# A change to a kernel

A Trainium2 kernel in Tile for eight cores. Each change is traced through the code before it is run; then its result is given, and at the end why.

## The inputs

From the reference program:

~~~python
D_MODEL = 1024
BATCH = 1
SEQ = 2048
DEPTH = 1
MIX_WIDTH = D_MODEL
RWKV_WIDTH = MIX_WIDTH // 2
POOL_WIDTH = MIX_WIDTH - RWKV_WIDTH
HEAD_DIM = 64
RWKV_HEADS = RWKV_WIDTH // HEAD_DIM
DECAY_LORA = 64
AAA_LORA = 64
GATE_LORA = 128
POOL_WINDOWS = (2, 4, 8, 16)
POOL_GROUPS = len(POOL_WINDOWS)
POOL_GROUP_DIM = POOL_WIDTH // POOL_GROUPS
RWKV_COLS = 3 * RWKV_WIDTH + DECAY_LORA + AAA_LORA + GATE_LORA
IN_COLS = RWKV_COLS + POOL_WIDTH
RWKV_SPLITS = (RWKV_WIDTH, 2 * RWKV_WIDTH, 3 * RWKV_WIDTH,
               3 * RWKV_WIDTH + DECAY_LORA, 3 * RWKV_WIDTH + DECAY_LORA + AAA_LORA)
D_FF = 2816
CONV_WIDTH = 3
NORM_EPS = 1e-6
GN_EPS = 64e-5
kernel_name = 'hymba_rwkv7_pool_convffn'
_drawn_inputs = setup_float32
def setup_float32(seed: int = 0) -> dict:
    key = jax.random.key(0)
    ks = jax.random.split(key, 24)
    n = lambda k, s: jax.random.normal(k, s, jnp.float32)
    L = DEPTH
    return {
        'x': n(ks[0], (BATCH, SEQ, D_MODEL)),
        'pre_mix_norm': 1.0 + 0.05 * n(ks[1], (L, D_MODEL)),
        'w_in': n(ks[2], (L, D_MODEL, IN_COLS)) * D_MODEL ** -0.5,
        'mu_shift': jax.random.uniform(ks[3], (L, RWKV_COLS), jnp.float32),
        'w0': -1.0 + 0.5 * n(ks[4], (L, RWKV_WIDTH)),
        'w_decay_up': n(ks[5], (L, DECAY_LORA, RWKV_WIDTH)) * 0.5 * DECAY_LORA ** -0.5,
        'a0': 0.1 * n(ks[6], (L, RWKV_WIDTH)),
        'w_aaa_up': n(ks[7], (L, AAA_LORA, RWKV_WIDTH)) * 0.5 * AAA_LORA ** -0.5,
        'w_gate_up': n(ks[8], (L, GATE_LORA, RWKV_WIDTH)) * GATE_LORA ** -0.5,
        'k_k': 0.85 + 0.05 * n(ks[9], (L, RWKV_WIDTH)),
        'k_a': 1.0 + 0.05 * n(ks[10], (L, RWKV_WIDTH)),
        'r_k': 0.1 * n(ks[11], (L, RWKV_HEADS, HEAD_DIM)),
        'ln_x_w': 1.0 + 0.05 * n(ks[12], (L, RWKV_WIDTH)),
        'ln_x_b': 0.01 * n(ks[13], (L, RWKV_WIDTH)),
        'w_pool': n(ks[14], (L, POOL_GROUPS, POOL_GROUP_DIM, POOL_GROUP_DIM)) * POOL_GROUP_DIM ** -0.5,
        'pool_scale': 1.0 + 0.05 * n(ks[15], (L, POOL_WIDTH)),
        'w_out': n(ks[16], (L, MIX_WIDTH, D_MODEL)) * MIX_WIDTH ** -0.5,
        'post_mix_norm': 1.0 + 0.05 * n(ks[17], (L, D_MODEL)),
        'pre_ffn_norm': 1.0 + 0.05 * n(ks[18], (L, D_MODEL)),
        'w_up': n(ks[19], (L, D_MODEL, 2 * D_FF)) * D_MODEL ** -0.5,
        'conv_w': n(ks[20], (L, CONV_WIDTH, 2 * D_FF)) * CONV_WIDTH ** -0.5,
        'conv_b': 0.01 * n(ks[21], (L, 2 * D_FF)),
        'w_down': n(ks[22], (L, D_FF, D_MODEL)) * D_FF ** -0.5,
        'post_ffn_norm': 1.0 + 0.05 * n(ks[23], (L, D_MODEL)),
    }
def setup_float32(seed=0):
    import zlib
    import numpy as np
    out = dict(_drawn_inputs(seed))
    spreads = {}
    factors = {'k_k': 8.0, 'ln_x_b': 8.0, 'conv_b': 6.668}
    for name, (base, spread) in spreads.items():
        noise = np.random.default_rng([zlib.crc32(name.encode()), seed]).standard_normal(out[name].shape)
        drawn = base * np.exp(spread * noise) if base else spread * noise
        out[name] = jnp.asarray(drawn.astype(out[name].dtype))
    for name, factor in factors.items():
        out[name] = (out[name] * factor).astype(out[name].dtype)
    return out
def setup_inputs():
    return {k: jnp.asarray(v).astype(jnp.bfloat16) for k, v in setup_float32(0).items()}
~~~

## The kernel

This version passes the check below. Parts that the changes do not touch are left out, as marked.

~~~python
import math
import ml_dtypes
import numpy as np
from contextlib import ExitStack
import concourse.bass as bass
from concourse import mybir
BF = mybir.dt.bfloat16
F32 = mybir.dt.float32
I32 = mybir.dt.int32
AF = mybir.ActivationFunctionType
OP = mybir.AluOpType
AX = mybir.AxisListType
GROUPS = [list(range(8))]
DECAY_C = math.exp(-0.5)
WINDOWS = (2, 4, 8, 16)
def input_shard_spec():
    return {}
def _constants():
    p = np.arange(128)[:, None]
    f = np.arange(128)[None, :]
    s = p % 64
    t64 = np.arange(64)[None, :]
    cols = {}
    cols["ident"] = (p == f)
    cols["tri"] = (p // 64 == f // 64) & (p <= f)
    cols["tris"] = (p // 64 == f // 64) & (p < f)
    cols["blkc"] = (p // 64 == np.arange(2)[None, :])
    cols["one"] = (p >= 0) & (f >= 0)
    cols["i64"] = (s == t64)
    cols["cen"] = 1.0 * (p == f) - (p // 64 == f // 64) / 64.0
    cols["ma"] = (s < t64)
    cols["mr"] = (s <= t64)
    cols["l0"] = (s // 2 == t64 // 2) & (s <= t64)
    for i in range(1, 6):
        m = 1 << i
        cols["n%d" % i] = ((s // (2 * m) == t64 // (2 * m)) & (s % (2 * m) >= m) & (t64 % (2 * m) < m)) | (s == t64)
    for g, w in enumerate(WINDOWS):
        cols["band%d" % g] = 1.0 * ((p <= f) & (p > f - w)) - w * (p == f)
        t16 = np.arange(16)[None, :]
        cols["prev%d" % g] = (p - 128 > t16 - w)
        cols["halo%d" % g] = (p < 16) & (p - 16 > t16 - w)
    off, parts, at = {}, [], 0
    for k, v in cols.items():
        v = np.broadcast_to(np.asarray(v, dtype=np.float32), (128, v.shape[1]))
        off[k] = (at, at + v.shape[1])
        at += v.shape[1]
        parts.append(v)
    cb = np.concatenate(parts, axis=1).astype(ml_dtypes.bfloat16)
    tab = np.zeros((8, 128, 80), np.float32)
    for c in range(8):
        for g, w in enumerate(WINDOWS):
            cnt = np.minimum(256 * c + np.arange(16) + 1, w)
# ... lines 53 to 56 left out
    for c in range(8):
        for g, w in enumerate(WINDOWS):
            cnt = np.minimum(256 * c + np.arange(128) + 1, w)
            band0[c, :, g, :] = 1.0 * ((p <= f) & (p > f - w)) - cnt[None, :] * (p == f)
    return cb, off, tab.reshape(1024, 80), band0.reshape(1024, 512).astype(ml_dtypes.bfloat16)
def kernel(tc, ins, outs):
    nc = tc.nc
    V, A, G, PE = nc.vector, nc.scalar, nc.gpsimd, nc.tensor
    mm = PE.matmul
# ... lines 66 to 68 left out
    band_d = nc.inline_tensor(band_np)
    pid_s = nc.sync.partition_id()
    pid_v = nc.vector.partition_id()
    x_d = ins["x"]
    top = ExitStack()
    cst = top.enter_context(tc.sbuf_pool(name="cst", bufs=1))
    wbig = top.enter_context(tc.sbuf_pool(name="wbig", bufs=1))
    sA = ExitStack()
    tA = sA.enter_context(tc.sbuf_pool(name="tA", bufs=1))
    sW = ExitStack()
    t1 = sW.enter_context(tc.sbuf_pool(name="win", bufs=1, side="right"))
    ps = top.enter_context(tc.psum_pool(name="ps", bufs=4))
    ph = top.enter_context(tc.psum_pool(name="ph", bufs=4))
    def bank(shape, dt=F32):
        return ps.tile(shape, dt, name="bk", tag="bk")
    def hold(shape, dt=F32):
        return ph.tile(shape, dt, name="hd", tag="hd")
    vd = cst.tile([128, 48], F32, name="vd")
    V.memset(vd[:, 32:33], -0.5)
    wz = t1.tile([128, 512], BF, name="wz")
    V.memset(wz[:], 0.0)
    pw = ph.tile([128, 512], F32, name="hd", tag="hd")
    hn = t1.tile([128, 3, 1024], BF, name="hn")
    scr = t1.tile([128, 2, 1024], BF, name="scr")
    xh = t1.tile([16, 1024], BF, name="xh")
    xt = cst.tile([128, 2, 1024], BF, name="xt")
    cb = cst.tile([128, cb_np.shape[1]], BF, name="cb")
    tab = cst.tile([128, 80], F32, name="tab")
    nc.sync.dma_start(out=xt[:, 0, :], in_=x_d[0, bass.ds(pid_s * 256, 128), :])
    nc.sync.dma_start(out=xt[:, 1, :], in_=x_d[0, bass.ds(pid_s * 256 + 128, 128), :])
    nc.sync.dma_start(out=xh[:], in_=x_d[0, bass.ds((pid_s * 256 + 2032) % 2048, 16), :])
    nc.scalar.dma_start(out=cb[:, 0:128], in_=cb_d[:, 0:128])
    def C(k):
        return cb[:, off[k][0]:off[k][1]]
    ident = C("ident")
    place = [("pre_mix_norm", 8), ("mu_shift", 14), ("a0", 4), ("k_k", 4), ("k_a", 4), ("r_k", 4), ("pool_scale", 4),
             ("pre_ffn_norm", 8)]
    nv = sum(n for _, n in place)
    vec = t1.tile([nv, 128], BF, name="vec")
    vo, at = {}, 0
    for i, (k, n) in enumerate(place):
        vo[k] = at
        ap = ins[k]
        ap = ap[:, :].rearrange("o (r c) -> (o r) c", c=128) if k != "r_k" else ap[0, :, :].rearrange("(r h) c -> r (h c)", h=2)
        (nc.gpsimd if i % 2 else nc.scalar).dma_start(out=vec[at:at + n, :], in_=ap)
        at += n
    A.activation(vd[:, 40:41], vd[:, 32:33], AF.Exp)
    nc.sync.dma_start(out=tab[:], in_=tab_d[bass.ds(pid_s * 128, 128), :])
    wi = ins["w_in"]
    wt = {}
    def load_in(k, c0, n, pool):
        wt[k] = pool.tile([128, 8, n], BF, name="win_" + k)
        nc.sync.dma_start(out=wt[k][:], in_=wi[0, :, c0:c0 + n].rearrange("(k p) f -> p k f", p=128))
    wd = t1.tile([128, 512], BF, name="wd")
    w0t = t1.tile([1, 512], BF, name="w0t")
    load_in("l", 1536, 256, t1)
    nc.scalar.dma_start(out=cb[:, 128:], in_=cb_d[:, 128:])
    nc.gpsimd.dma_start(out=wd[0:64, :], in_=ins["w_decay_up"][0, :, :])
    nc.gpsimd.dma_start(out=wd[64:128, :], in_=ins["w_aaa_up"][0, :, :])
    nc.gpsimd.dma_start(out=w0t[:], in_=ins["w0"][:, :])
    load_in("k", 512, 512, t1)
    load_in("v", 1024, 512, t1)
    load_in("r", 0, 512, tA)
    load_in("p", 1792, 512, tA)
    wg = cst.tile([128, 512], BF, name="wg")
    wpl = cst.tile([128, 4, 128], BF, name="wpl")
    rows = cst.tile([128, 2, 512], BF, name="rows")
    grow = cst.tile([128, 2, 1024], BF, name="grow")
    band0 = tA.tile([128, 4, 128], BF, name="band0")
    nc.sync.dma_start(out=wg[:], in_=ins["w_gate_up"][0, :, :])
    nc.sync.dma_start(out=wpl[:], in_=ins["w_pool"][0, :, :, :].rearrange("g c d -> c g d"))
    nc.sync.dma_start(out=band0[:].rearrange("p g t -> p (g t)"), in_=band_d[bass.ds(pid_s * 128, 128), :])
    for i, k in enumerate(("ln_x_w", "ln_x_b")):
        nc.sync.dma_start(out=rows[:, i, :], in_=ins[k][:, :].broadcast_to([128, 512]))
    wo = wbig.tile([128, 8, 1024], BF, name="wo")
    nc.sync.dma_start(out=wo[:], in_=ins["w_out"][0, :, :].rearrange("(k p) f -> p k f", p=128))
    for i, k in enumerate(("post_mix_norm", "post_ffn_norm")):
        nc.sync.dma_start(out=grow[:, i, :], in_=ins[k][:, :].broadcast_to([128, 1024]))
    cvec = cst.tile([88, 2, 128], BF, name="cvec")
    for i, src in enumerate((ins["conv_w"][0, 2, :], ins["conv_w"][0, 1, :], ins["conv_w"][0, 0, :], ins["conv_b"][0, :])):
        nc.sync.dma_start(out=cvec[44 * (i % 2):44 * (i % 2) + 44, i // 2, :], in_=src.rearrange("(r c) -> r c", c=128))
    wu = []
    def load_up(i, dst):
        pair = []
        for half in range(2):
            t = dst(half)
            c0 = half * 2816 + 256 * i
            nc.sync.dma_start(out=t, in_=ins["w_up"][0, :, c0:c0 + 256].rearrange("(k p) f -> p k f", p=128))
            pair.append(t)
        wu.append(pair)
    wuA = wbig.tile([128, 4, 8, 256], BF, name="wuA")
    NPRE = 5
    for i in range(NPRE):
        if i < 2:
            load_up(i, lambda half: wuA[:, 2 * i + half, :, :])
        else:
            load_up(i, lambda half: wbig.tile([128, 8, 256], BF, name="wu%d_%d" % (i, half))[:])
    vc = cst.tile([128, nv], F32, name="vc")
    cvc = cst.tile([128, 2, 88], F32, name="cvc")
    omu, ha0, cka, hka = vd[:, 0:14], vd[:, 16:20], vd[:, 20:24], vd[:, 24:28]
    def col(k, i=0):
        return vc[:, vo[k] + i:vo[k] + i + 1]
    def rsqrt(out, x, n, pool, between=()):
        ti = pool.tile([128, n], I32, name="rs_i", bufs=2)
        t = pool.tile([128, n], F32, name="rs_t", bufs=2)
        y = pool.tile([128, n], F32, name="rs_y", bufs=2)
        V.tensor_scalar(ti[:], x.bitcast(I32), 1, None, OP.logical_shift_right)
        between = list(between)
        V.tensor_scalar(ti[:], ti[:], -1.0, float(0x5f3759df), OP.mult, OP.add)
        cur = ti[:].bitcast(F32)
        for last in (False, True):
            V.tensor_tensor(t[:], cur, cur, OP.mult)
            if between:
                between.pop(0)()
            V.scalar_tensor_tensor(t[:], t[:], -0.5, x, OP.mult, OP.mult)
            if between:
                between.pop(0)()
            V.scalar_tensor_tensor(out if last else y[:], t[:], 1.5, cur, OP.add, OP.mult)
            cur = y[:]
    st = cst.tile([128, 3, 4], F32, name="st")
    hT = tA.tile([128, 8, 272], BF, name="hT")
    ALL = {mybir.EngineType.PE, mybir.EngineType.Activation, mybir.EngineType.DVE, mybir.EngineType.Pool}
    order = ExitStack()
    order.enter_context(tc.manual_schedule(engines=ALL))
    def warm(n):
        for _ in range(n):
            mm(pw[:], lhsT=wz[:, 0:128], rhs=wz[:], start=True, stop=True)
    def sumsq(eng, src, n, dst, k):
        if eng is A:
            A.activation(scr[:n, 0, 0:k], src, AF.Square, accum_out=dst)
        else:
            V.scalar_tensor_tensor(scr[:n, 1, 0:k], src, 1.0, src, OP.mult, OP.mult, accum_out=dst)
    warm(10)
    pt = bank([128, nv], BF)
    PE.transpose(pt[:], vec[:], ident[:nv, :nv])
    warm(5)
# ... lines 205 to 211 left out
    for t in range(3):
        n = 128 if t < 2 else 16
        G.tensor_scalar(st[:n, t, 2:3], st[:n, t, 0:1], st[:n, t, 1:2], 1024e-6, OP.add, OP.add)
        G.tensor_tensor(st[:n, t, 3:4], st[:n, t, 2:3], vd[:n, 32:33], OP.pow)
    G.tensor_tensor(st[:16, 2, 3:4], st[:16, 2, 3:4], tab[:16, 64:65], OP.mult)
    for t in range(2):
        V.tensor_scalar(hn[:, t, :], xt[:, t, :], st[:, t, 3:4], 32.0, OP.mult, OP.mult)
    for t in range(2):
        for kq in range(2):
            pt = bank([128, 4, 128], BF)
            for k4 in range(4):
                PE.transpose(pt[:, k4, :], hn[:, t, 512 * kq + 128 * k4:512 * kq + 128 * k4 + 128], ident)
            o = hT[:, 4 * kq:4 * kq + 4, 16 + 128 * t:144 + 128 * t]
            nd = 4 - 4 * kq + 2 * kq * t
            if nd:
                V.tensor_tensor(o[:, 0:nd, :], pt[:, 0:nd, :], gcol[:, 4 * kq:4 * kq + nd].unsqueeze(2).broadcast_to([128, nd, 128]), OP.mult)
            for k4 in range(nd, 4):
                A.mul(o[:, k4, :], pt[:, k4, :], gcol[:, 4 * kq + k4:4 * kq + k4 + 1])
        warm(2)
        if t == 0:
            V.tensor_scalar(hn[:16, 2, :], xh[:], st[:16, 2, 3:4], 32.0, OP.mult, OP.mult)
    pt = bank([128, 8, 16], BF)
    for k in range(8):
        PE.transpose(pt[:, k, :], hn[:16, 2, 128 * k:128 * k + 128], ident[:16, :16])
    warm(2)
    V.tensor_tensor(hT[:, :, 0:16], pt[:], gcol.unsqueeze(2).broadcast_to([128, 8, 16]), OP.mult)
    V.tensor_scalar(omu, vc[:, vo["mu_shift"]:vo["mu_shift"] + 14], -1.0, 1.0, OP.mult, OP.add)
    V.tensor_scalar(ha0, vc[:, vo["a0"]:vo["a0"] + 4], 0.5, None, OP.mult)
    turn = [0]
    def proj(w, c, lo):
        turn[0] += 1
        pt = (hold if turn[0] % 2 else bank)([128, 272 - lo])
        for k in range(8):
            mm(pt[:], lhsT=w[:, k, 128 * c:128 * c + 128], rhs=hT[:, k, lo:272], start=(k == 0), stop=(k == 7))
        return pt
    def mix(pt, mi, out, pool=tA):
        tmp = pool.tile([128, 256], F32, name="mixt", bufs=3)
        A.mul(tmp[:], pt[:, 1:257], omu[:, mi:mi + 1])
        V.scalar_tensor_tensor(out, pt[:, 0:256], col("mu_shift", mi), tmp[:], OP.mult, OP.add)
    lo32 = t1.tile([128, 2, 256], F32, name="lo32")
    lora = t1.tile([128, 256], BF, name="lora")
    sg = tA.tile([128, 256], BF, name="sg")
    kb = t1.tile([128, 4, 256], BF, name="kb")
    kk = t1.tile([128, 4, 256], BF, name="kk")
    sq = t1.tile([128, 4, 256], BF, name="sq")
    lwb = t1.tile([128, 2, 512], BF, name="lwb")
    al = t1.tile([128, 4, 256], BF, name="al")
    eL = tA.tile([128, 4, 256], BF, name="eL")
    eM = t1.tile([128, 4, 256], BF, name="eM")
    eN = t1.tile([128, 4, 256], BF, name="eN")
    aN = t1.tile([128, 4, 256], BF, name="aN")
    ri = t1.tile([128, 4, 256], BF, name="ri")
    vb = tA.tile([128, 4, 256], BF, name="vb")
    km = tA.tile([128, 4, 256], BF, name="km")
    AR = tA.tile([128, 4, 2, 256], BF, name="AR")
    bt = tA.tile([128, 4, 256], BF, name="bt")
    kt = tA.tile([128, 4, 256], BF, name="kt")
    hq = t1.tile([128, 16], F32, name="hq")
    hr = t1.tile([128, 16], F32, name="hr")
    hb = t1.tile([128, 16, 64], BF, name="hb")
    def a4(x):
        return x.rearrange("p b (c t) -> p (b c) t", t=64)
    def kblock(b):
        mix(proj(wt["k"], b, 15), 4 + b, kb[:, b, :])
        V.tensor_scalar(kk[:, b, :], kb[:, b, :], col("k_k", b), -1.0, OP.mult, OP.mult)
        (G if b < 3 else V).tensor_tensor(sq[:, b, :], kk[:, b, :], kk[:, b, :], OP.mult)
    def alpha(b):
        pa = bank([128, 256])
        mm(pa[:], lhsT=wd[64:128, 128 * b:128 * b + 128], rhs=lora[64:128, :], start=True, stop=True)
        A.activation(al[:, b, :], pa[:], AF.Tanh, bias=ha0[:, b:b + 1], scale=0.5)
# ... lines 282 to 286 left out
    kblock(2)
    pzs = [bank([128, 512]), bank([128, 512])]
    for pz in pzs:
        mm(pz[:], lhsT=C("one")[0:1, :], rhs=w0t[:], start=True, stop=False)
    for t, pz in enumerate(pzs):
        mm(pz[:], lhsT=lora[0:64, 128 * t:128 * t + 128], rhs=wd[0:64, :], start=False, stop=True)
        lw = t1.tile([128, 512], F32, name="lw")
        A.activation(lw[:], pz[:], AF.Tanh, scale=0.5)
        V.tensor_scalar(lwb[:, t, :], lw[:], -0.5 * DECAY_C, -0.5 * DECAY_C, OP.mult, OP.add)
    kblock(3)
    alpha(0)
    alpha(1)
    pq = bank([128, 2, 8])
    for b in range(3):
        for t in range(2):
# ... lines 302 to 345 left out
    def mix_mul(pt, mi):
        tmps[mi] = tA.tile([128, 256], F32, name="mixt", bufs=3)
        A.mul(tmps[mi][:], pt[:, 1:257], omu[:, mi:mi + 1])
    def mix_add(pt, mi, out):
        V.scalar_tensor_tensor(out, pt[:, 0:256], col("mu_shift", mi), tmps[mi][:], OP.mult, OP.add)
# ... lines 351 to 361 left out
    AT = tA.tile([128, 2, 2, 8, 64], BF, name="AT")
    AI, TT = AT[:, 0, :, :, :], AT[:, 1, :, :, :]
    TN = tA.tile([128, 2, 8, 64], BF, name="TN")
    btd = tA.tile([128, 4, 256], BF, name="btd")
    ktd = tA.tile([128, 4, 256], BF, name="ktd")
    DG = tA.tile([128, 16, 64], BF, name="DG")
    i64 = C("i64")
    dec = a4(eL[:])[:, :, 63:64].broadcast_to([128, 16, 64])
    def wide(k):
        return C(k).unsqueeze(1).broadcast_to([128, 8, 64])
    def units():
        for u in range(8):
            for c2 in range(2):
                yield u, slice(64 * c2, 64 * c2 + 64)
# ... lines 376 to 386 left out
        V.tensor_tensor(AI[:, j, :, :], AI[:, j, :, :], wide("i64"), OP.add)
# ... lines 388 to 400 left out
    def level(i, slot_a=(), post=()):
        gs = []
        for j in range(2):
# ... lines 404 to 406 left out
            g = tA.tile([128, 8, 64], BF, name="gs", bufs=3)
# ... lines 408 to 432 left out
    sB = ExitStack()
    tB = sB.enter_context(tc.sbuf_pool(name="tB", bufs=1, side="right", reuse_waits="tile"))
    RHS = tB.tile([128, 2, 8, 128], BF, name="RHS", tag="s1")
    Bk = tB.tile([128, 2, 512], BF, name="Bk", tag="s4")
    Kk = tB.tile([128, 2, 512], BF, name="Kk")
    Vk = tB.tile([128, 2, 512], BF, name="Vk")
    Vu = tA.tile([128, 2, 512], BF, name="Vu")
    Gka = tB.tile([128, 2, 8, 64], BF, name="Gka")
    Gkr = tB.tile([128, 2, 8, 64], BF, name="Gkr")
    Gbr = tB.tile([128, 2, 8, 64], BF, name="Gbr")
    held = {}
    def p_gka(j):
        held["gka", j] = pg = bank([128, 8, 64])
        r = slice(64 * j, 64 * j + 64)
        for t in range(2):
            for b in range(4):
                for c2 in range(2):
                    tok = slice(128 * t + 64 * c2, 128 * t + 64 * c2 + 64)
                    mm(pg[64 * c2:64 * c2 + 64, 4 * t + b, :], lhsT=kt[r, b, tok], rhs=AR[r, b, 0, tok], start=True, stop=True)
    def p_tr(name, src, t):
        held[name, t] = pt = bank([128, 512], BF)
        for b in range(4):
            PE.transpose(pt[:, 128 * b:128 * b + 128], src[:, b, 128 * t:128 * t + 128], ident)
    def p_cen(t):
        held["cen", t] = pt = bank([128, 512])
        for b in range(4):
            mm(pt[:, 128 * b:128 * b + 128], lhsT=vb[:, b, 128 * t:128 * t + 128], rhs=C("cen"), start=True, stop=True)
    def p_akv(t):
        held["akv", t] = pv = bank([128, 8, 64])
        for h in range(8):
            b, j = h // 2, h % 2
            for c2 in range(2):
                r = slice(64 * c2, 64 * c2 + 64)
                mm(pv[r, h, :], lhsT=Gka[r, j, 4 * t + b, :], rhs=Vk[r, t, 64 * h:64 * h + 64], start=True, stop=True)
    def e_gka(j):
        V.tensor_tensor(Gka[:, j, :, :], held["gka", j][:], wide("ma"), OP.mult)
    def e_cp(name, dst, t, eng=None):
        src = held[name, t][:]
        (eng or A.copy)(dst, src.rearrange("p (h v) -> p h v", v=64) if len(dst.shape) == 3 and len(src.shape) == 2 else src)
    L = lambda f, *a: (lambda: f(*a))
# ... lines 473 to 481 left out
    def fill(n):
        for _ in range(n):
            if side:
                side.pop(0)()
    rb = tA.tile([128, 4, 256], BF, name="rb")
    rk = tA.tile([128, 4, 256], BF, name="rk")
    rp = {}
    def r_piece(b, part):
        if part == 0:
            rp[b] = bank([128, 257])
        for k in range(4 * part, 4 * part + 4):
            mm(rp[b][:], lhsT=wt["r"][:, k, 128 * b:128 * b + 128], rhs=hT[:, k, 15:272], start=(k == 0), stop=(k == 7))
    def r_post(b):
        mix_mul(rp[b], b)
        mix_add(rp[b], b, rb[:, b, :])
        V.tensor_tensor(AR[:, b, 1, :], rb[:, b, :], eL[:, b, :], OP.mult)
        A.mul(rk[:, b, :], rb[:, b, :], col("r_k", b))
    side = [L(r_piece, 0, 0), L(r_piece, 0, 1), L(r_piece, 1, 0), L(r_piece, 1, 1), L(r_post, 0),
            L(r_piece, 2, 0), L(r_piece, 2, 1), L(r_post, 1), L(r_piece, 3, 0), L(r_piece, 3, 1), L(r_post, 2), L(r_post, 3)]
    UW = tB.tile([128, 2, 8, 128], BF, name="UW", tag="s2")
    NM = tB.tile([128, 4, 4, 128], BF, name="NM")
    MN = tB.tile([128, 4, 2, 4, 64], BF, name="MN", tag="s5")
    for t in range(2):
        for hh in range(2):
            pu = hold([128, 4, 128])
            for h4 in range(4):
                h = 4 * hh + h4
                b, j = h // 2, h % 2
                for c2 in range(2):
                    r = slice(64 * c2, 64 * c2 + 64)
                    mm(pu[r, h4, :], lhsT=TT[r, j, 4 * t + b, :], rhs=RHS[r, t, h, :], start=True, stop=True)
            (V.tensor_copy if hh else A.copy)(UW[:, t, 4 * hh:4 * hh + 4, :], pu[:])
        e_cp("ktd", Kk[:, t, :], t)
        fill(2)
        for c2 in range(2):
            c = 2 * t + c2
            r = slice(64 * c2, 64 * c2 + 64)
            p1 = hold([128, 512])
            for b in range(4):
                for j in range(2):
                    h = 2 * b + j
                    o = slice(64 * j, 64 * j + 64)
                    hs = slice(64 * h, 64 * h + 64)
                    if c == 0:
                        q = p1[o, 128 * b:128 * b + 128]
                        mm(q, lhsT=Bk[r, t, hs], rhs=UW[r, t, h, :], start=True, stop=False)
                        mm(q[:, 0:64], lhsT=Kk[r, t, hs], rhs=Vk[r, t, hs], start=False, stop=True)
                    else:
                        qm, qn = p1[o, 64 * b:64 * b + 64], p1[o, 256 + 64 * b:256 + 64 * b + 64]
                        mm(qm, lhsT=UW[r, t, h, 64:128], rhs=Bk[r, t, hs], start=True, stop=True)
# ... lines 532 to 534 left out
            if c == 0:
                q = p1[:].rearrange("p (b k) -> p b k", b=4)
                A.copy(NM[:, 0, :, 0:64], q[:, :, 0:64])
                V.tensor_tensor(NM[:, 0, :, 64:128], q[:, :, 64:128], dg, OP.add)
            else:
                q = p1[:].rearrange("p (a b k) -> p a b k", a=2, b=4)
                V.tensor_tensor(MN[:, c, 0, :, :], q[:, 0, :, :], dg, OP.add)
                A.copy(MN[:, c, 1, :, :], q[:, 1, :, :])
        fill(1)
    for c in range(1, 4):
        for hb_ in range(2):
            pc = hold([128, 2, 128])
            for b2 in range(2):
                b = 2 * hb_ + b2
                for j in range(2):
                    o = slice(64 * j, 64 * j + 64)
                    mm(pc[o, b2, :], lhsT=MN[o, c, 0, b, :], rhs=NM[o, c - 1, b, :], start=True, stop=False)
                    mm(pc[o, b2, 0:64], lhsT=i64[o, :], rhs=MN[o, c, 1, b, :], start=False, stop=True)
            (A.copy if hb_ else V.tensor_copy)(NM[:, c, 2 * hb_:2 * hb_ + 2, :], pc[:])
        if c < 3:
            fill(1)
    MX = tB.tile([128, 3, 4, 64], BF, name="MX")
    snd = tB.tile([128, 2, 4, 64], BF, name="snd")
    rcv = tB.tile([128, 8, 2, 4, 64], BF, name="rcv", tag="s3")
    def prodT(c):
        pm = bank([128, 4, 64])
        for b in range(4):
            for j in range(2):
                o = slice(64 * j, 64 * j + 64)
                prev = NM[o, max(c - 1, 0), b, 64:128]
                mm(pm[o, b, :], lhsT=prev, rhs=MN[o, c, 0, b, :] if c else i64[o, :], start=True, stop=True)
        return pm
    A.copy(snd[:, 0, :, :], prodT(3)[:])
    V.tensor_copy(snd[:, 1, :, :], NM[:, 3, :, 0:64])
    with tc.collective(replica_groups=GROUPS, shared_outs=[rcv[:]], sems=1) as cc:
        (recv,) = cc.sems
        inc = cc.remote_dma_broadcast_einops(
            rcv[:].rearrange("p r a b k -> p r (a b k)"), snd[:].rearrange("p a b k -> p (a b k)"),
            remote_sem=recv, repeat="R p f -> S p R f")
        cc.wait_inc(recv, inc, acquire=[rcv[:]])
    order.close()
    fill(99)
    for t in range(2):
        p_tr("vu", vb, t)
        e_cp("vu", Vu[:, t, :], t)
    for j in range(2):
        r = slice(64 * j, 64 * j + 64)
        for src, dst in ((bt, Gbr), (kt, Gkr)):
            pg = bank([128, 8, 64])
            for t in range(2):
                for b in range(4):
                    for c2 in range(2):
                        tok = slice(128 * t + 64 * c2, 128 * t + 64 * c2 + 64)
                        mm(pg[64 * c2:64 * c2 + 64, 4 * t + b, :], lhsT=src[r, b, tok], rhs=AR[r, b, 1, tok], start=True, stop=True)
            if dst is Gbr:
                V.tensor_tensor(dst[:, j, :, :], pg[:], wide("mr"), OP.mult)
            else:
                A.copy(dst[:, j, :, :], pg[:])
                G.tensor_tensor(dst[:, j, :, :], dst[:, j, :, :], wide("mr"), OP.mult)
    G.tensor_tensor(rk[:], rk[:], km[:], OP.mult)
    QT = tB.tile([128, 2, 2, 4, 64], BF, name="QT")
    def qt(c2):
        r = slice(64 * c2, 64 * c2 + 64)
        pq = bank([128, 8, 64])
        for t in range(2):
            for b in range(4):
                for j in range(2):
                    h = 2 * b + j
                    mm(pq[64 * j:64 * j + 64, 4 * t + b, :], lhsT=UW[r, t, h, 64:128],
                       rhs=Gbr[r, j, 4 * t + b, :], start=True, stop=True)
        for t in range(2):
            tok = slice(128 * t + 64 * c2, 128 * t + 64 * c2 + 64)
            V.tensor_tensor(QT[:, c2, t, :, :], pq[:, 4 * t:4 * t + 4, :], AR[:, :, 1, tok], OP.add)
    pY = [hold([128, 2, 4, 64]), hold([128, 2, 4, 64])]
    def yloc(t):
        for h in range(8):
            b, j = h // 2, h % 2
            for c2 in range(2):
                r = slice(64 * c2, 64 * c2 + 64)
                mm(pY[j][r, t, b, :], lhsT=Gbr[r, j, 4 * t + b, :], rhs=UW[r, t, h, 0:64], start=(t == 0 and b == 0), stop=False)
                mm(pY[j][r, t, b, :], lhsT=Gkr[r, j, 4 * t + b, :], rhs=Vk[r, t, 64 * h:64 * h + 64], start=False, stop=False)
    wgt = tB.tile([128, 2, 512], BF, name="wgt")
    zg = tB.tile([128, 2, 512], BF, name="zg")
    def gates(t):
        pb = bank([128, 8])
        for b in range(4):
            mm(pb[:, 2 * b:2 * b + 2], lhsT=rk[:, b, 128 * t:128 * t + 128], rhs=C("blkc"), start=True, stop=True)
        bo = tB.tile([128, 8], F32, name="bo", bufs=2)
        A.copy(bo[:], pb[:])
        pg = bank([128, 512])
        mm(pg[:], lhsT=sg[:, 128 * t:128 * t + 128], rhs=wg[:], start=True, stop=True)
        gt = tB.tile([128, 512], BF, name="gt", bufs=2)
        A.copy(gt[:], pg[:])
        G.tensor_tensor(wgt[:, t, :], gt[:], rows[:, 0, :], OP.mult)
        G.tensor_tensor(zg[:, t, :].rearrange("p (h v) -> p h v", v=64), Vu[:, t, :].rearrange("p (h v) -> p h v", v=64),
                        bo[:].unsqueeze(2).broadcast_to([128, 8, 64]), OP.mult)
        G.tensor_tensor(zg[:, t, :], zg[:, t, :], rows[:, 1, :], OP.add)
        G.tensor_tensor(zg[:, t, :], zg[:, t, :], gt[:], OP.mult)
    upt = tB.tile([128, 2, 512], BF, name="upt", tag="s4")
    uph = tB.tile([16, 512], BF, name="uph")
    pp = {}
    def p_piece(t, part):
        lo, n, dst = ((16, 128, upt[:, 0, :]), (144, 128, upt[:, 1, :]), (0, 16, uph[:]))[t]
        if part == 0:
            pp[t] = bank([128, 512])
        for k in range(2 * part, 2 * part + 2):
            mm(pp[t][:n, :], lhsT=hT[:, k, lo:lo + n], rhs=wt["p"][:, k, :], start=(k == 0), stop=(k == 7))
        if part == 3:
            A.copy(dst, pp[t][:n, :])
    def mxc(c):
        A.copy(MX[:, c, :, :], prodT(c)[:])
# ... lines 646 to 648 left out
    SA = tB.tile([128, 8, 4, 64], BF, name="SA")
    SC = tB.tile([128, 4, 4, 64], BF, name="SC")
# ... lines 651 to 653 left out
    for i in range(1, 7):
        for hb_ in range(2):
            pc = ps.tile([128, 2, 64], F32, name="bk", tag="bk")
            bs = slice(2 * hb_, 2 * hb_ + 2)
            for b2 in range(2):
                b = 2 * hb_ + b2
                for j in range(2):
                    o = slice(64 * j, 64 * j + 64)
                    prev = rcv[o, 0, 1, b, :] if i == 1 else SA[o, i, b, :]
                    mm(pc[o, b2, :], lhsT=rcv[o, i, 0, b, :], rhs=prev, start=True, stop=True)
            V.tensor_tensor(SA[:, i + 1, bs, :], pc[:], rcv[:, i, 1, bs, :], OP.add)
        V.scalar_tensor_tensor(SC[:, 0, :, :], SA[:, i + 1, :, :], tab[:, 73 + i:74 + i], SC[:, 0, :, :], OP.mult, OP.add)
        fill(2 if i < 6 else 0)
    for c in (2, 1, 0):
        pc = bank([128, 4, 64])
        for b in range(4):
            for j in range(2):
                o = slice(64 * j, 64 * j + 64)
                mm(pc[o, b, :], lhsT=MX[o, c, b, :], rhs=SC[o, 0, b, :], start=True, stop=True)
        V.tensor_tensor(SC[:, c + 1, :, :], pc[:], NM[:, c, :, 0:64], OP.add)
    pd = tB.tile([128, 4, 256], BF, name="pd")
    ym = tA.tile([128, 8, 256], BF, name="ym")
    def pool_all():
        fill(99)
        for g in range(4):
            gs_ = slice(128 * g, 128 * g + 128)
            pt = bank([128, 256])
            mm(pt[:, 0:128], lhsT=upt[:, 0, gs_], rhs=band0[:, g, :], start=True, stop=False)
            mm(pt[:, 0:16], lhsT=uph[:, gs_], rhs=C("halo%d" % g)[0:16, :], start=False, stop=True)
# ... lines 683 to 686 left out
        for g in range(4):
            pt = bank([128, 256])
            mm(pt[:], lhsT=wpl[:, g, :], rhs=pd[:, g, :], start=True, stop=True)
            A.mul(ym[:, 4 + g, :], pt[:], col("pool_scale", g))
    x2 = cst.tile([128, 2, 1024], BF, name="x2")
    h2 = tB.tile([128, 2, 1024], BF, name="h2", tag="s1")
    h2T = cst.tile([128, 8, 258], BF, name="h2T")
    hal = cst.tile([128, 9, 16], BF, name="hal")
    hs = cst.tile([128, 16], BF, name="hs")
    V.memset(hal[:, 0, :], 0.0)
    scr2 = tB.tile([128, 1024], BF, name="scr2")
    yb = tB.tile([128, 2, 512], BF, name="yb")
    yw = tB.tile([128, 2, 8, 64], F32, name="yw", tag="s2")
    ysq = tB.tile([128, 2, 2, 4, 64], F32, name="ysq", tag="s5")
    gst = tB.tile([128, 3, 2, 8], F32, name="gst")
    ss = tB.tile([128, 2, 8], F32, name="ss")
    pos = {}
    for t in (1, 0):
        for h in range(8):
            b, j = h // 2, h % 2
            o = slice(64 * j, 64 * j + 64)
            for c2 in range(2):
                mm(pY[j][64 * c2:64 * c2 + 64, t, b, :], lhsT=QT[o, c2, t, b, :], rhs=SC[o, 2 * t + c2, b, :], start=False, stop=(t == 0 and b == 3))
    def gnorm():
        def hv(x, j):
            return x.rearrange("p t (b j v) -> p t b j v", j=2, v=64)[:, :, :, j, :]
        for j in range(2):
            A.activation(ysq[:, j, :, :, :], pY[j][:], AF.Square)
        for j in range(2):
            V.reduce_sum(gst[:, 0, :, :].rearrange("p t (b j) -> p t b j", j=2)[:, :, :, j], ysq[:, j, :, :, :], axis=AX.X)
        V.tensor_scalar(gst[:, 1, :, :], gst[:, 0, :, :], 1.0 / 64, 64e-5, OP.mult, OP.add)
        rsqrt(gst[:, 2, :, :].rearrange("p t h -> p (t h)"), gst[:, 1, :, :].rearrange("p t h -> p (t h)"), 16, tB)
        for t in (1, 0):
# ... lines 720 to 723 left out
        for t in (1, 0):
            V.tensor_tensor(yb[:, t, :].rearrange("p (h v) -> p h v", v=64), yw[:, t, :, :],
                            gst[:, 2, t, :].unsqueeze(2).broadcast_to([128, 8, 64]), OP.mult)
            V.tensor_tensor(yb[:, t, :], yb[:, t, :], zg[:, t, :], OP.add)
    def wout(t, ks):
        for n in range(2):
            if (t, n) not in pos:
                pos[t, n] = hold([128, 512])
            for k in ks:
                mm(pos[t, n][:], lhsT=ym[:, k, 128 * t:128 * t + 128], rhs=wo[:, k, 512 * n:512 * n + 512], start=(k == 4), stop=(k == 3))
    def ytr(t):
        pt = bank([128, 512], BF)
        for b in range(4):
            PE.transpose(pt[:, 128 * b:128 * b + 128], yb[:, t, 128 * b:128 * b + 128], ident)
        A.copy(ym[:, 0:4, 128 * t:128 * t + 128], pt[:].rearrange("p (b t) -> p b t", b=4))
    def rstd(dst, s0, s1):
        G.tensor_scalar(dst, s0, s1, 1.0 / 1024, OP.add, OP.mult)
        G.tensor_scalar(dst, dst, 1e-6, None, OP.add)
        G.tensor_tensor(dst, dst, vd[:, 32:33], OP.pow)
    xg = tB.tile([128, 2, 1024], F32, name="xg", tag="s3")
    def norm1(t):
        s_ = ss[:, t, :]
        for n in range(2):
            s = slice(512 * n, 512 * n + 512)
            A.activation(scr2[:, s], pos[t, n][:], AF.Square, accum_out=s_[:, n:n + 1])
            V.tensor_tensor(xg[:, t, s], pos[t, n][:], grow[:, 0, s], OP.mult)
        rstd(s_[:, 2:3], s_[:, 0:1], s_[:, 1:2])
        for n in range(2):
            s = slice(512 * n, 512 * n + 512)
            V.scalar_tensor_tensor(x2[:, t, s], xg[:, t, s], s_[:, 2:3], xt[:, t, s], OP.mult, OP.add)
            A.activation(scr2[:, s], x2[:, t, s], AF.Square, accum_out=s_[:, 4 + n:5 + n])
    def norm2(t):
        s_ = ss[:, t, :]
        rstd(s_[:, 6:7], s_[:, 4:5], s_[:, 5:6])
        V.tensor_scalar(h2[:, t, :], x2[:, t, :], s_[:, 6:7], None, OP.mult)
        gcol2 = vc[:, vo["pre_ffn_norm"]:vo["pre_ffn_norm"] + 8]
        for kq in range(2):
            pt = bank([128, 4, 128], BF)
            for k4 in range(4):
                PE.transpose(pt[:, k4, :], h2[:, t, 512 * kq + 128 * k4:512 * kq + 128 * k4 + 128], ident)
            o = h2T[:, 4 * kq:4 * kq + 4, 2 + 128 * t:130 + 128 * t]
            if kq == 0:
                V.tensor_tensor(o, pt[:], gcol2[:, 0:4].unsqueeze(2).broadcast_to([128, 4, 128]), OP.mult)
            else:
                for k4 in range(4):
                    A.mul(o[:, k4, :], pt[:, k4, :], gcol2[:, 4 + k4:5 + k4])
    def halo():
        V.tensor_copy(hs[:].rearrange("p (k t) -> p k t", t=2), h2T[:, :, 256:258])
        with tc.collective(replica_groups=GROUPS, shared_outs=[hal[:, 1:9, :]], sems=1) as cc:
            (recv,) = cc.sems
            inc = cc.remote_dma_broadcast_einops(hal[:, 1:9, :], hs[:], remote_sem=recv, repeat="R p f -> S p R f")
            cc.wait_inc(recv, inc, acquire=[hal[:, 1:9, :]])
    gnorm()
    pool_all()
    wout(1, (4, 5, 6, 7))
    ytr(1)
    wout(1, (0, 1, 2, 3))
    norm1(1)
    wout(0, (4, 5, 6, 7))
    ytr(0)
    wout(0, (0, 1, 2, 3))
    norm2(1)
    halo()
    norm1(0)
    norm2(0)
    pt = bank([128, 2, 128], BF)
    for i in range(2):
        PE.transpose(pt[:, i, 0:88], cvec[:, i, :], ident[:88, :88])
    V.tensor_copy(cvc[:], pt[:, :, 0:88])
    V.tensor_copy(h2T[:, :, 0:2], hal[:, bass.ds(pid_v, 1), :].rearrange("p o (k t) -> p (o k) t", t=2))
    sB.close()
    sA.close()
    fp = top.enter_context(tc.sbuf_pool(name="ffn", bufs=1, side="right", reuse_waits="tile"))
    fa = top.enter_context(tc.sbuf_pool(name="ffa", bufs=1))
    wdn = []
    for i in range(11):
        if i >= 2 and i < 8:
            load_up(i + 3, lambda half: fp.tile([128, 8, 256], BF, name="wu%d_%d" % (i + 3, half))[:])
        t = fp.tile([128, 2, 1024], BF, name="wdn%d" % i)
        nc.sync.dma_start(out=t[:], in_=ins["w_down"][0, 256 * i:256 * i + 256, :].rearrange("(k p) f -> p k f", p=128))
        wdn.append(t)
    act = fa.tile([128, 22, 256], BF, name="act")
    ev = [wbig.tile([128, 8, 1024], BF, name="ev0", tag="wo"), wbig.tile([128, 8, 1024], BF, name="ev1", tag="wuA")]
    dn = {}
    for n in range(2):
        dn[0, n] = hold([128, 512])
    def down(j, t):
        for n in range(2):
            mm(dn[t, n][:], lhsT=act[:, j, 128 * t:128 * t + 128], rhs=wdn[j // 2][:, j % 2, 512 * n:512 * n + 512],
               start=(j == 0), stop=(j == 21))
    def w_c(tap, i):
        return (cvc[:, 0, i:i + 1], cvc[:, 0, 44 + i:45 + i], cvc[:, 1, i:i + 1], cvc[:, 1, 44 + i:45 + i])[tap]
    for j in range(22):
        cv = []
        for half in range(2):
            pu = bank([128, 258])
            for k in range(8):
                mm(pu[:], lhsT=wu[j // 2][half][:, k, 128 * (j % 2):128 * (j % 2) + 128], rhs=h2T[:, k, :], start=(k == 0), stop=(k == 7))
            i = 22 * half + j
            c0 = fa.tile([128, 256], F32, name="c0", bufs=4)
            A.activation(c0[:], pu[:, 2:258], AF.Identity, bias=w_c(3, i), scale=w_c(0, i))
            V.scalar_tensor_tensor(c0[:], pu[:, 1:257], w_c(1, i), c0[:], OP.mult, OP.add)
            c1 = fa.tile([128, 256], BF if half else F32, name="c1_%d" % half, bufs=3)
            V.scalar_tensor_tensor(c1[:], pu[:, 0:256], w_c(2, i), c0[:], OP.mult, OP.add)
            cv.append(c1)
        ge = fa.tile([128, 256], BF, name="ge", bufs=3)
        A.activation(ge[:], cv[0][:], AF.Gelu_apprx_tanh)
        V.tensor_tensor(act[:, j, :], ge[:], cv[1][:], OP.mult)
        if j > 1:
            down(j - 2, 0)
    down(20, 0)
    down(21, 0)
    scr3 = fa.tile([128, 512], BF, name="scr3", bufs=2)
    def finish(t):
        ss = fa.tile([128, 8], F32, name="sf", bufs=2)
        fo = fa.tile([128, 1024], BF, name="fo", bufs=2)
        for n in range(2):
            A.activation(scr3[:], dn[t, n][:], AF.Square, accum_out=ss[:, n:n + 1])
        V.tensor_tensor(ss[:, 2:3], ss[:, 0:1], ss[:, 1:2], OP.add)
        V.tensor_scalar(ss[:, 2:3], ss[:, 2:3], 1.0 / 1024, 1e-6, OP.mult, OP.add)
        G.tensor_tensor(ss[:, 3:4], ss[:, 2:3], vd[:, 32:33], OP.pow)
        for n in range(2):
            s = slice(512 * n, 512 * n + 512)
            V.scalar_tensor_tensor(fo[:, s], dn[t, n][:], ss[:, 3:4], grow[:, 1, s], OP.mult, OP.mult)
        V.tensor_tensor(fo[:], fo[:], x2[:, t, :], OP.add)
        with tc.collective(replica_groups=GROUPS, shared_outs=[ev[t][:]], sems=1) as cc:
            (recv,) = cc.sems
            inc = cc.remote_dma_broadcast_einops(ev[t][:], fo[:], remote_sem=recv, repeat="R p f -> S p R f")
            cc.wait_inc(recv, inc, acquire=[ev[t][:]])
        nc.sync.dma_start(out=outs[0][0, :, :].rearrange("(r t p) f -> p t r f", r=8, t=2)[:, t, :, :], in_=ev[t][:])
    finish(0)
    for n in range(2):
        dn[1, n] = hold([128, 512])
    for j in range(22):
        down(j, 1)
    finish(1)
    top.close()
~~~

## The check

Each version is built for the chip and then run in the instruction-level simulator with its race detector on. The run must end, and the outputs must be finite and agree with the reference within bounds. A version can fail by a data race, a semaphore race, a deadlock, NaN or inf, wrong values, a read of memory that it has not written, or a refusal by the build. The simulator fills memory that was never written with NaN and refuses most reads of bytes that still belong to an earlier tile. Tile gives a tile its slot at its first write; tiles of one tag take their slots in the order in which the code first writes them, while other ready work may be reordered; a deadlock over slots is found when the kernel is built.

## Change 1, to the kernel above

~~~diff
--- before.py
+++ after.py
@@ -4,6 +4,7 @@
 from contextlib import ExitStack
 import concourse.bass as bass
 from concourse import mybir
+from concourse.replica_groups import get_cc_xor_peer_info
 BF = mybir.dt.bfloat16
 F32 = mybir.dt.float32
 I32 = mybir.dt.int32
@@ -803,7 +804,19 @@
         nc.sync.dma_start(out=t[:], in_=ins["w_down"][0, 256 * i:256 * i + 256, :].rearrange("(k p) f -> p k f", p=128))
         wdn.append(t)
     act = fa.tile([128, 22, 256], BF, name="act")
-    ev = [wbig.tile([128, 8, 1024], BF, name="ev0", tag="wo"), wbig.tile([128, 8, 1024], BF, name="ev1", tag="wuA")]
+    ev0 = wbig.tile([128, 8, 1024], BF, name="ev0", tag="wo")
+    ev1 = wbig.tile([128, 2, 8, 512], BF, name="ev1", tag="wuA")
+    x2r = fa.tile([128, 2, 512], BF, name="x2r")
+    grow2 = fa.tile([128, 512], BF, name="grow2")
+    for n in range(2):
+        for q in range(2):
+            nc.sync.dma_start(out=x2r[64 * n:64 * n + 64, q, :], in_=x2[64 * q:64 * q + 64, 1, 512 * n:512 * n + 512])
+        nc.sync.dma_start(out=grow2[64 * n:64 * n + 64, :], in_=ins["post_ffn_norm"][:, 512 * n:512 * n + 512].broadcast_to([64, 512]))
+    fold = fa.tile([128, 128], F32, name="fold")
+    for n in range(2):
+        V.tensor_copy(fold[:, 64 * n:64 * n + 64], C("i64"))
+    last = ExitStack()
+    cc = last.enter_context(tc.collective(replica_groups=GROUPS, shared_outs=[ev0[:], ev1[:]], sems=3))
     dn = {}
     for n in range(2):
         dn[0, n] = hold([128, 512])
@@ -833,28 +846,62 @@
             down(j - 2, 0)
     down(20, 0)
     down(21, 0)
-    scr3 = fa.tile([128, 512], BF, name="scr3", bufs=2)
-    def finish(t):
-        ss = fa.tile([128, 8], F32, name="sf", bufs=2)
-        fo = fa.tile([128, 1024], BF, name="fo", bufs=2)
-        for n in range(2):
-            A.activation(scr3[:], dn[t, n][:], AF.Square, accum_out=ss[:, n:n + 1])
-        V.tensor_tensor(ss[:, 2:3], ss[:, 0:1], ss[:, 1:2], OP.add)
-        V.tensor_scalar(ss[:, 2:3], ss[:, 2:3], 1.0 / 1024, 1e-6, OP.mult, OP.add)
-        G.tensor_tensor(ss[:, 3:4], ss[:, 2:3], vd[:, 32:33], OP.pow)
-        for n in range(2):
-            s = slice(512 * n, 512 * n + 512)
-            V.scalar_tensor_tensor(fo[:, s], dn[t, n][:], ss[:, 3:4], grow[:, 1, s], OP.mult, OP.mult)
-        V.tensor_tensor(fo[:], fo[:], x2[:, t, :], OP.add)
-        with tc.collective(replica_groups=GROUPS, shared_outs=[ev[t][:]], sems=1) as cc:
-            (recv,) = cc.sems
-            inc = cc.remote_dma_broadcast_einops(ev[t][:], fo[:], remote_sem=recv, repeat="R p f -> S p R f")
-            cc.wait_inc(recv, inc, acquire=[ev[t][:]])
-        nc.sync.dma_start(out=outs[0][0, :, :].rearrange("(r t p) f -> p t r f", r=8, t=2)[:, t, :, :], in_=ev[t][:])
-    finish(0)
+    def deliver(sem, own, slots, store):
+        for arm in tc.SwitchCoreId([mybir.EngineType.Pool]):
+            rank = arm.logical % 8
+            def to_root(r):
+                return get_cc_xor_peer_info(arm.logical - rank + r, r, node_id_4=arm.node_id_4)
+            if rank:
+                to = to_root(rank)
+                cc.remote_dma(slots[:, rank, :], own, remote_sem=sem, pid=to.peer_pid, routing_id=to.peer_routing_id,
+                              dma_engine_mask=to.peer_dma_mask)
+            else:
+                cc.wait_entry_barrier(synchronizes=[slots])
+                cc.wait_inc(sem, sum(to_root(r).peer_dma_mask.bit_count() for r in range(1, 8)), acquire=[slots])
+        with tc.If(pid_s == 0):
+            store()
+    out_r = outs[0][0, :, :].rearrange("(r t p) f -> p t r f", r=8, t=2)
+    fo = fa.tile([128, 1024], BF, name="fo")
+    sf = fa.tile([128, 3, 8], F32, name="sf")
+    scr3 = fa.tile([128, 512], BF, name="scr3")
+    xg3 = fa.tile([128, 2, 512], F32, name="xg3")
+    def root(dst, src):
+        V.tensor_scalar(dst, src, 1.0 / 1024, 1e-6, OP.mult, OP.add)
+        G.tensor_tensor(dst, dst, vd[:, 32:33], OP.pow)
     for n in range(2):
-        dn[1, n] = hold([128, 512])
-    for j in range(22):
-        down(j, 1)
-    finish(1)
+        A.activation(scr3[:], dn[0, n][:], AF.Square, accum_out=sf[:, 0, n:n + 1])
+    V.tensor_tensor(sf[:, 0, 2:3], sf[:, 0, 0:1], sf[:, 0, 1:2], OP.add)
+    root(sf[:, 0, 3:4], sf[:, 0, 2:3])
+    for n in range(2):
+        s = slice(512 * n, 512 * n + 512)
+        V.scalar_tensor_tensor(fo[:, s], dn[0, n][:], sf[:, 0, 3:4], grow[:, 1, s], OP.mult, OP.mult)
+    V.tensor_tensor(fo[:], fo[:], x2[:, 0, :], OP.add)
+    def store0():
+        nc.sync.dma_start(out=out_r[:, 0, 0, :], in_=fo[:])
+        nc.sync.dma_start(out=out_r[:, 0, 1:8, :], in_=ev0[:, 1:8, :])
+    deliver(cc.sems[0], fo[:], ev0[:], store0)
+    def finish(q):
+        d = dl[q]
+        A.activation(scr3[:], d[:], AF.Square, accum_out=sf[:, 1 + q, 0:1])
+        V.tensor_tensor(xg3[:, q, :], d[:], grow2[:], OP.mult)
+        pt = bank([128, 1])
+        mm(pt[:], lhsT=fold[:], rhs=sf[:, 1 + q, 0:1], start=True, stop=True)
+        root(sf[:, 1 + q, 3:4], pt[:])
+        fq = fa.tile([128, 512], BF, name="fq%d" % q)
+        V.scalar_tensor_tensor(fq[:], xg3[:, q, :], sf[:, 1 + q, 3:4], x2r[:, q, :], OP.mult, OP.add)
+        def store():
+            for n in range(2):
+                h = slice(64 * n, 64 * n + 64)
+                to = out_r[64 * q:64 * q + 64, 1, :, 512 * n:512 * n + 512]
+                nc.sync.dma_start(out=to[:, 0, :], in_=fq[h, :])
+                nc.sync.dma_start(out=to[:, 1:8, :], in_=ev1[h, q, 1:8, :])
+        deliver(cc.sems[1 + q], fq[:], ev1[:, q, :, :], store)
+    dl = [hold([128, 512]), hold([128, 512])]
+    for q in range(2):
+        for j in range(22):
+            for n in range(2):
+                mm(dl[q][64 * n:64 * n + 64, :], lhsT=act[:, j, 128 + 64 * q:192 + 64 * q],
+                   rhs=wdn[j // 2][:, j % 2, 512 * n:512 * n + 512], start=(j == 0), stop=(j == 21))
+        finish(q)
+    last.close()
     top.close()
~~~

### Trace

1. The hunks, in order.
   - Import: `get_cc_xor_peer_info`.
   - Buffers: `ev0` keeps tag "wo"; `ev1` becomes [128, 2, 8, 512] on tag "wuA". New in `fa`: `x2r`, `grow2`, `fold`. One collective with three semaphores opens before the FFN loop.
   - Tail: `scr3`, `fo` and `sf` shrink; `xg3`, `fq0` and `fq1` appear. `dn[1, n]` becomes `dl[0]`, `dl[1]` on tag "hd". `deliver` replaces the broadcasts, with stores only under `tc.If(pid_s == 0)`.

2. `ev1` size. 2·8·512·2 = 16384 bytes per partition; `wuA` is 4·8·256·2 = 16384. The tag does not grow, and "wo" still holds 8·1024·2 = 16384.

3. Is there room? The final layout in bytes, padded to 32:
   - `cst`: 192 + 4096 + 3744 (`cb`, 1858 columns) + 320 + 1024 + 1024 + 2048 + 4096 + 512 + 224 (`vc`, 50 columns) + 704 + 64 + 4096 + 4128 + 288 + 32 = 26592.
   - `wbig`: 16384·2 + 6·4096 = 57344.
   - `fp`: twelve `wu` tiles 49152 plus eleven `wdn` tiles 45056 = 94208.
   - `fa`: `act` 11264, `x2r` 2048, `grow2` 1024, `fold` 512, `c0` 4096, `c1_0` 3072, `c1_1` 1536, `ge` 1536, `fo` 2048, `sf` 96, `scr3` 1024, `xg3` 4096, `fq` 2·1024 = 34400.
   - Total 212544. The Trainium skill's SBUF page gives 224 KiB less 16 KiB of descriptor scratch, about 208 KiB. That leaves about 300 bytes. A left-out line that made another `cst` tile could spend this; the printed tiles fit.

4. Does opening the collective early let peers overwrite live weights? `shared_outs=[ev0[:], ev1[:]]` comes before the loop, and `wuA` is read by `wu[j // 2]` for j = 0..3 after it. `ev1` can take its slot only after `wuA` is released, and that release depends on every accessor, including matmuls traced later. The entry signal then waits for j = 3. Does that close a cycle? Those matmuls need `h2T`, `wuA` and "bk" banks, none of them dependent on the collective. `order.close()` ended the manual schedule long before, so the signal may be placed after them. No cycle shows.

5. New inputs. `x2r[64n.., q, :]` takes `x2[64q.., 1, 512n..]`; `norm1(1)` wrote these x2 bytes, and the copy is a [64, 512] block with partitions in dim 0. `grow2` halves take columns 512n of `post_ffn_norm`. Both partition halves are filled. `fold` casts `i64` from bf16 into columns 0..63 and 64..127, so fold[p, f] = 1 where p % 64 = f % 64. All are written before use.

6. The last-half matmuls. For q = 0, j = 0, n = 0: `lhsT=act[:, 0, 128:192]` gives 64 rows at partitions 0..63. With n = 1 the rows are 64..127, columns 512..1023. Both carry `start=(j == 0)` in one bank: does the second clear the first's bits? By the Trainium skill's PSUM page the zero region is the bank times the written quadrants: quadrants 0–1 against 2–3, so they are independent. At j = 11 both add; at j = 21 both stop. K is 128 for both, so no two row tiles are involved. q = 1 uses act columns 192..255.

7. "hd" slots. `dn[0, 0]`, `dn[0, 1]`, `dl[0]` and `dl[1]` make four against bufs=4. Earlier holders, the `pos` tiles, are last read in `norm1`, upstream of the FFN. No slot cycle.

8. `finish(q)`. Row 64n + p of `dl[q]` is token 128 + 64q + p, columns 512n... The square sums land in `sf[:, 1 + q, 0:1]`; the fold matmul gives each row f the value s[f % 64] + s[f % 64 + 64], the whole 1024-column sum. Operands are fp32 in SBUF on both sides and the output is one fp32 column in a fresh "bk" bank. VectorE reads PSUM with one tensor input; the GpSimd `pow` reads only SBUF. `fq` = normed·gain + x2, matching the removed formula. For t = 0, `fo` uses `sf[:, 0, 3:4]` and `grow[:, 1, s]` as before.

9. Who sends to whom? On rank 3, `to_root(3)` passes its own logical id with distance 3, whose XOR is the group base. The root passes base + r with r for r = 1..7, the same arguments the sender used, so the summed mask bits match the senders' masks if each engine posts one increment. Each delivery has its own semaphore (`sems[0]`, `sems[1]`, `sems[2]`), so increments of one cannot satisfy another's wait.

10. Is the root ordered with arriving data? It signals entry once the slots are free, calls `wait_entry_barrier`, then waits for all seven with `acquire=[slots]`. Senders call only `remote_dma`; no printed line shows its barrier wait, though the removed broadcast likewise had none spelled out. The Trainium skill does not say, so no fault can be built there. Peers wait on the root's readiness, and the root's Pool waits on peers' sends, which need no later root step.

11. Reads by the stores. `store0` reads `fo` and `ev0[:, 1:8, :]`; slot 0, never written, is not read. The other stores read `fq[h, :]` and `ev1[h, q, 1:8, :]`. Over q = 0, 1 and n = 0, 1 the destinations tile t = 1 exactly: 64 tokens × 8 ranks × 512 columns each. While q = 0 is stored, peers may write q = 1: disjoint bytes. Source buffers `fo`, `fq0` and `fq1` have one use each, so no later write overtakes a send.

12. Removed waits. The two broadcast collectives and their waits go; each has a `deliver` in its place. Only rank 0 now writes `outs[0]`; formerly every core wrote a full copy. Whether the other cores' copies are compared is not shown. The whole output does get written on rank 0.

13. Weighing. The riskiest access is the remote write into `ev1` over `wuA`, closed by the slot release behind the j = 3 matmuls together with the entry barrier. The remaining risks are the margin of about 300 bytes, the single-core store and the peer-mask count. No printed line leads to a failure, so the forecast is a pass.

Verdict before the run: it passes the check (chance of passing: 66 in 100).

### Result

The version passed the check.

## Why change 1 passed

A near version read memory that it had not written, or went out of bounds:

~~~text
concourse.bass_interp.WorkerFailure: Worker process crashed during simulation: 4 (exit code 1)
Worker 4 raised RuntimeError: Attempt to read data for sbuf tensor ev1_2232 (id: 164) accessed memory that's potentially conflicting with
- wuA_180 (line 160, id: 29)
~~~

From that version to this one:

~~~diff
--- before.py
+++ after.py
@@ -859,5 +859,6 @@
                 cc.wait_entry_barrier(synchronizes=[slots])
                 cc.wait_inc(sem, sum(to_root(r).peer_dma_mask.bit_count() for r in range(1, 8)), acquire=[slots])
-        store()
+        with tc.If(pid_s == 0):
+            store()
     out_r = outs[0][0, :, :].rearrange("(r t p) f -> p t r f", r=8, t=2)
     fo = fa.tile([128, 1024], BF, name="fo")
@@ -877,5 +878,5 @@
     V.tensor_tensor(fo[:], fo[:], x2[:, 0, :], OP.add)
     def store0():
-        nc.scalar.dma_start(out=out_r[:, 0, 0, :], in_=fo[:])
+        nc.sync.dma_start(out=out_r[:, 0, 0, :], in_=fo[:])
         nc.sync.dma_start(out=out_r[:, 0, 1:8, :], in_=ev0[:, 1:8, :])
     deliver(cc.sems[0], fo[:], ev0[:], store0)
@@ -893,7 +894,6 @@
                 h = slice(64 * n, 64 * n + 64)
                 to = out_r[64 * q:64 * q + 64, 1, :, 512 * n:512 * n + 512]
-                eng = nc.sync if n else nc.scalar
-                eng.dma_start(out=to[:, 0, :], in_=fq[h, :])
-                eng.dma_start(out=to[:, 1:8, :], in_=ev1[h, q, 1:8, :])
+                nc.sync.dma_start(out=to[:, 0, :], in_=fq[h, :])
+                nc.sync.dma_start(out=to[:, 1:8, :], in_=ev1[h, q, 1:8, :])
         deliver(cc.sems[1 + q], fq[:], ev1[:, q, :, :], store)
     dl = [hold([128, 512]), hold([128, 512])]
~~~

The easiest place to break is the store on cores that receive nothing. In `deliver` only the arm with `rank` 0 has `cc.wait_entry_barrier(synchronizes=[slots])` and `cc.wait_inc(..., acquire=[slots])`; the other arms only send. So on cores 1 to 7 nothing fills `ev0` or `ev1`, whose slots (tags "wo" and "wuA") last held `wo` and `wuA`.

`with tc.If(pid_s == 0):` around `store()` keeps those cores from reading `ev0[:, 1:8, :]` and `ev1[h, q, 1:8, :]`. In the near version `store()` ran bare on every core, and worker 4 stopped on a read of `ev1`, at bytes "potentially conflicting with" `wuA`: the earlier tile of that tag. The move of the stores from `nc.scalar` to `nc.sync` likely goes with the condition, which tests `pid_s`; it is not what the message names.

On core 0 the reads are sound. `wait_inc` executes nothing there; it makes later reads of the acquired buffer wait for the count. A dependent after the join waits for the largest count over the arms, so the stores wait for all seven senders. Slot 0, never sent, is never read: it comes from `fo` or `fq`. The rule comes from the checker's statement on earlier tiles and from the message.

On a chip. No chip run of this version is shown, and a pass in the simulator leaves that open.

The trace in hindsight. Step 11 decides it only in part: it checks slot 0 and the tiling of the destinations, but does not say that cores 1 to 7 never receive `ev1`. Step 12 sees that "only rank 0 now writes" the output, yet treats the condition as a question of comparison, not as the guard of the read. The result settles that doubt, and those on the margin of about 300 bytes, the mask counts of step 9 and the senders' barrier of step 10.

Step 10 is false where the root "then waits for all seven" and where "the root's Pool waits on peers' sends": `wait_inc` holds no engine, and the root's later accesses to `slots` wait. Step 1 is false where it says that `sf` shrinks: two buffers of 32 bytes become one of 96, so it grows, and only `scr3` and `fo` shrink. The sums of step 3 recount to 212544. Steps 9 and 10 rest in part on builder behaviour that is not printed.

To carry over. When a broadcast becomes a gather to one core, check that every read of the receive buffer is confined to the core that receives, since on the others that slot still holds the earlier tile.
